# A change to a kernel

A Trainium2 kernel in raw Bass. Each change is traced through the code before it is run; then its result is given, and at the end why.

## The inputs

From the reference program:

~~~python
D_MODEL = 1024
BATCH = 1
SEQ = 512
DEPTH = 1
D_FF = 2816
D_PLE = 256
D_GMLP = D_MODEL
N_SGU_GROUPS = 4
CHUNK = 128
D_POOL = D_MODEL
POOL_WINDOWS = (2, 4, 8, 16)
N_POOL_GROUPS = len(POOL_WINDOWS)
D_IN = 2 * D_GMLP + D_POOL + 2 * D_MODEL
EPS = 1e-6
PLE_DIM = 256
D_MIX = D_MODEL
HEAD_DIM = 64
RMS_EPS = 1e-6
CONV_W = D_MIX // 4
CONV_K = 3
NSA_HEADS = 6
NSA_KV_HEADS = 2
NSA_GROUP = NSA_HEADS // NSA_KV_HEADS
NSA_W = NSA_HEADS * HEAD_DIM
NSA_KV_W = NSA_KV_HEADS * HEAD_DIM
CMP_BLOCK = 32
CMP_STRIDE = 16
SLC_BLOCK = 64
SLC_TOPK = 16
WIN = 512
Q_BLOCK = 128
FORCE_SCORE = 1e4
DIL_PAIRS = ((128, 1), (512, 4), (2048, 16))
DIL_HEADS_PER_PAIR = 2
DIL_HEADS = DIL_HEADS_PER_PAIR * len(DIL_PAIRS)
DIL_W = DIL_HEADS * HEAD_DIM
DIL_BLOCK = 128
IN_SIZES = ((CONV_W,) * 4
            + (NSA_W,) + (NSA_KV_W,) * 6
            + (NSA_HEADS * 3, NSA_W)
            + (DIL_W,) * 4)
D_IN_2 = sum(IN_SIZES)
_drawn_inputs = setup_inputs
def setup_inputs(seed=0):
    out = dict(first_inputs(seed))
    for name, value in second_inputs(seed + 1).items():
        if name != "x":
            out[name + "_2"] = value
    return out
def setup_inputs(seed=0):
    import zlib
    import numpy as np
    out = dict(_drawn_inputs(seed))
    spreads = {}
    factors = {'ffn1_pre_g': 4.346,
     'ffn1_post_g': 6.114,
     'mix_pre_g': 3.965,
     'sgu_norm_g': 23.774,
     'sgu_b': 8.0,
     'pool_scale': 6.094,
     'mix_post_g': 4.649,
     'ffn2_pre_g': 7.28,
     'ffn2_post_g': 8.0,
     'ple_pre_g': 8.0,
     'ple_post_g': 5.193,
     'norm_mix_2': 3.697,
     'conv_b_2': 34.098,
     'cmp_pe_2': 3.257,
     'p_2': 4.297,
     'w_ple_gate_2': 6.116,
     'w_ple_proj_2': 4.275}
    for name, (base, spread) in spreads.items():
        noise = np.random.default_rng([zlib.crc32(name.encode()), seed]).standard_normal(out[name].shape)
        drawn = base * np.exp(spread * noise) if base else spread * noise
        out[name] = __import__('jax').numpy.asarray(drawn.astype(out[name].dtype))
    for name, factor in factors.items():
        out[name] = (out[name] * factor).astype(out[name].dtype)
    return out
~~~

## The kernel

This version passes the check below. Parts that the changes do not touch are left out, as marked.

~~~python
from contextlib import ExitStack
import concourse.bass as bass
from concourse import mybir
F32 = mybir.dt.float32
F32R = mybir.dt.float32r
BF16 = mybir.dt.bfloat16
ALU = mybir.AluOpType
ACT = mybir.ActivationFunctionType
AX = mybir.AxisListType.X
T = 512
D = 1024
FF = 2816
KD = D // 128
NEG = -1.0e30
EPS = 1e-6
NRAW = 3
NSPLIT = 3
AHEAD = 2
COLS = [("ffn1_pre_g", 8), ("ffn1_post_g", 8), ("mix_pre_g", 8), ("sgu_norm_g", 8), ("pool_scale", 8),
        ("mix_post_g", 8), ("ffn2_pre_g", 8), ("ffn2_post_g", 8), ("ple_pre_g", 8), ("ple_post_g", 8),
        ("norm_mix_2", 8), ("norm_final_2", 8), ("conv_w_2", 6), ("conv_b_2", 2)]
class Queue:
    def __init__(self, sem):
        self.sem, self.count, self.items, self.met = sem, 0, [], {}
    def put(self, make, *after, inc=True):
        waits = []
        for tok in flat(after):
            key = tok[0].name
            if self.met.get(key, 0) < tok[1]:
                self.met[key] = tok[1]
                waits.append(tok)
        self.items.append((waits, make, self.sem if inc else None))
        if inc:
            self.count += 1
            return (self.sem, self.count)
        return None
    def run(self, eng):
        for waits, make, sem in self.items:
            for s, v in waits:
                eng.wait_ge(s, v)
            ins = make(eng)
            if sem is not None:
                ins.then_inc(sem, 1)
def flat(toks):
    for t in toks:
        if t is None:
            continue
        if isinstance(t, list):
            yield from flat(t)
        else:
            yield t
def now(*toks):
    last = {}
    for s, v in flat(toks):
        if s.name not in last or last[s.name][1] < v:
            last[s.name] = (s, v)
    return list(last.values())
class Ring:
    def __init__(self, aps):
        self.aps, self.free, self.at = aps, [[] for _ in aps], 0
    def take(self):
        i = self.at % len(self.aps)
        self.at += 1
        return i, self.aps[i], self.free[i]
class Operand:
    def __init__(self, hi, lo, first=0):
        self.hi, self.lo, self.first = hi, lo, first
        n = hi.shape[1]
        self.ready = [[] for _ in range(n)]
        self.war = [[] for _ in range(n)]
        self.part = [[None, None] for _ in range(n)]
def two_blocks(nc, a, out):
    ctx = ExitStack()
    with ctx:
        def sem(name):
            return ctx.enter_context(nc.semaphore(name))
        base, top = 16512, 229344
        place = {"at": base}
        def at(name, shape, dt, offset):
            return nc.alloc_sbuf_tensor_at(name, shape, dt, offset=offset)
        def sb(name, shape, dt):
            n = 1
            for s in shape[1:]:
                n *= s
            n *= 2 if dt == BF16 else 4
            o = place["at"]
            place["at"] = o + (n + 31) // 32 * 32
            assert place["at"] <= top, (name, place["at"] - top)
            return at(name, shape, dt, o), o
        h, _ = sb("h", [128, KD, T], F32)
        xh, _ = sb("xh", [128, KD, T], F32R)
        xl, _ = sb("xl", [128, KD, T], F32R)
        ah, ah_o = sb("ah", [128, KD, T], F32R)
# ... lines 94 to 97 left out
        raw, _ = sb("raw", [128, NRAW, 1024], F32)
        whi, _ = sb("whi", [128, NSPLIT, 1024], F32R)
        wlo, _ = sb("wlo", [128, NSPLIT, 1024], F32R)
        act_t, _ = sb("act_t", [128, 4, T], F32)
        tmp_t, _ = sb("tmp_t", [128, 4, T], F32)
        sq_t, _ = sb("sq_t", [128, 2, T], F32)
        rpre, _ = sb("rpre", [128, T], F32)
        rtok, _ = sb("rtok", [128, 4], F32)
        m_o = place["at"]
        place["at"] += 12 * 1024
        vnt, _ = sb("vnt", [128, 4, 256], F32)
        ident, _ = sb("ident", [128, 128], F32)
        identb, _ = sb("identb", [128, 128], BF16)
        ones, _ = sb("ones", [128, 128], F32)
        cols, _ = sb("cols", [128, 104], F32)
        half, _ = sb("half", [128, 16], F32)
        mcaus, _ = sb("mcaus", [128, 128], BF16)
        mband, _ = sb("mband", [128, 2, 128], BF16)
        md4, _ = sb("md4", [128, 2, 128], BF16)
        md16, _ = sb("md16", [128, 2, 128], BF16)
        mcmp, _ = sb("mcmp", [128, 4, 31], F32)
        eps, _ = sb("eps", [128, 1], F32)
        inv, _ = sb("inv", [128, 16], F32)
        gates, _ = sb("gates", [128, 4, 18], F32)
        mv, _ = sb("mv", [128, 4, 2], F32)
        bnst, _ = sb("bnst", [128, 4, 2, 6], F32)
        lnr, _ = sb("lnr", [128, 4], F32)
        poolw = at("poolw", [128, 4, 2, 256], F32, m_o)
        wst = at("wst", [128, 4, 128], F32, m_o + 8192)
        sgub = at("sgub", [128, 4, 128], F32, m_o + 10240)
        scr = at("scr", [128, 2, T], F32, bl_o)
        emb = at("emb", [128, 4, T], F32, ah_o)
        wsr = at("wsr", [128, 4, 128], F32, bh_o)
        vtok = f[:, :, :].rearrange("p k t -> p (k t)").rearrange("p (i c) -> p i c", i=4)
        cpad = at("cpad", [128, 4, 528], F32, f_o)
        csum = at("csum", [128, 2, 528], F32, f_o + 8448)
        diff = at("diff", [128, KD, T], F32, bl_o)
        prow = at("prow", [128, 4, 256], F32, bh_o + 6 * 2048)
        qn = at("qn", [128, 3, T], F32, bh_o)
        kvn = at("kvn", [128, 4, T], F32, bh_o + 6144)
        dq = at("dq", [128, 3, T], F32, bh_o + 14336)
        dk = at("dk", [128, 3, T], F32, bh_o + 20480)
        cab = at("cab", [128, 2, T], F32, bh_o + 14336)
        cac = at("cac", [128, 2, T], F32, bh_o + 18432)
# ... lines 142 to 149 left out
        w2s = at("w2s", [128, 2, 64], F32, bh_o + 26624 + 5408)
        dv = at("dv", [128, 4, 384], F32, ah_o)
        odil = at("odil", [128, 3, T], F32, m_o)
        nz = at("nz", [128, 3, T], F32, m_o + 6144)
# ... lines 154 to 158 left out
        G = [ctx.enter_context(nc.psum_tensor(f"G{i}", [128, T], F32)) for i in range(4)]
        X = [ctx.enter_context(nc.psum_tensor(f"X{i}", [128, T], F32)) for i in range(4)]
        gfree = [[] for _ in range(4)]
        xfree = [[] for _ in range(4)]
        pe, dve, sca, pool, sp = (Queue(sem(n)) for n in ("s_pe", "s_dve", "s_act", "s_pool", "s_sp"))
# ... lines 164 to 166 left out
        def load(q, dst, src, *after, waits=1):
            n_sem[0] += 1
            s = sem(f"s_ld{n_sem[0]}")
            q.put(lambda e: e.dma_start(dst, src).then_inc(s, 16), *after, inc=False)
            return (s, 16)
        def mm(o, lhs, rhs, start, stop, *after, inc=False):
            return pe.put(lambda e: e.matmul(o, lhs, rhs, start=start, stop=stop), *after, inc=inc)
        def tr(o, i, idn, *after, inc=False):
            return pe.put(lambda e: e.transpose(o, i, idn), *after, inc=inc)
        def act(o, i, fn, *after, **kw):
            return sca.put(lambda e: e.activation(o, i, fn, **kw), *after)
        def copy(q, o, i, *after):
            if q is sca:
                return act(o, i, ACT.Copy, *after)
            return q.put(lambda e: e.tensor_copy(o, i), *after)
        def tt(q, o, i0, i1, op, *after):
            return q.put(lambda e: e.tensor_tensor(o, i0, i1, op), *after)
        def stt(o, i0, s, i1, op0, op1, *after):
            return dve.put(lambda e: e.scalar_tensor_tensor(o, i0, s, i1, op0, op1), *after)
        def ts(q, o, i, s1, s2, op0, op1, *after):
            if s2 is None:
                return q.put(lambda e: e.tensor_scalar(o, i, s1, None, op0), *after)
            return q.put(lambda e: e.tensor_scalar(o, i, s1, s2, op0, op1), *after)
        def red(o, i, op, *after, **kw):
            return dve.put(lambda e: e.tensor_reduce(o, i, AX, op, **kw), *after)
        def rec(o, i, *after):
            return dve.put(lambda e: e.reciprocal(o, i), *after)
        acts = Ring([act_t[:, i, :] for i in range(4)])
        tmps = Ring([tmp_t[:, i, :] for i in range(4)])
        sqs = Ring([sq_t[:, i, :] for i in range(2)])
# ... lines 197 to 201 left out
        def add_units(pieces_of, nk, wid):
            first = len(units)
            for k0 in range(0, nk, 2):
                units.append((pieces_of(k0, min(2, nk - k0)), min(2, nk - k0), wid))
            return (first, nk, wid)
        def plain(w, parts, row0=0):
            def pieces(k0, n):
                o, got = 0, []
                for c0, c1 in parts:
                    src = w[row0 + k0 * 128:row0 + (k0 + n) * 128, c0:c1].rearrange("(k p) c -> p k c", p=128)
                    got.append((0, 128, 0, n, o, c1 - c0, src))
                    o += c1 - c0
                return got
            return pieces
        def send(j):
            pieces, nk, wid = units[j]
            s = j % NRAW
            after = split_done[j - NRAW] if j >= NRAW else []
            v = raw[:, s, 0:nk * wid].rearrange("p (k c) -> p k c", k=nk)
            for p0, p1, k0, n, o, c, src in pieces:
                dst = v[p0:p1, k0:k0 + n, o:o + c] if o is not None else c(v[p0:p1, k0])
                sp.put(lambda e, dst=dst, src=src: e.dma_start(dst, src).then_inc(raw_sem[s], 16), after, inc=False)
                raw_count[s] += 16
            raw_tok.append((raw_sem[s], raw_count[s]))
        def split(j):
            pieces, nk, wid = units[j]
            n = nk * wid
            r, d = j % NRAW, j % NSPLIT
            used = pe_done[j - NSPLIT] if j >= NSPLIT else None
            hi = act(whi[:, d, 0:n], raw[:, r, 0:n], ACT.Copy, raw_tok[j], used)
            lo = tt(dve, wlo[:, d, 0:n], raw[:, r, 0:n], whi[:, d, 0:n].bitcast(F32), ALU.subtract, hi, raw_tok[j], used)
            split_done.append([hi, lo])
        def ahead(n):
            while len(split_done) <= min(n + AHEAD, len(units) - 1) and len(split_done) - NSPLIT < len(pe_done):
                while sent[0] <= min(len(split_done) + NRAW - 1, len(units) - 1):
                    send(sent[0])
                    sent[0] += 1
                split(len(split_done))
        def ahead_one():
            ahead(len(split_done) - AHEAD)
        background = []
        def pump():
            while background:
                try:
                    next(background[0])
                    return
                except StopIteration:
                    background.pop(0)
        def drain_background():
            while background:
                pump()
        halves = (0, 1)
        def packed(m, hf):
            return 2 * hf + m // 2, G[2 * hf + m // 2][:, 256 * (m % 2):256 * (m % 2) + 256]
        def gemm(group, x, tiles, by_token=False, order=None, pumps=(), hooks=None, ks=None, steps=None, parts=None):
            first, nk, wid = group
            done = [None] * tiles
            order = order or list(range(tiles))
            steps = steps or [(ui, None) for ui in range((nk + 1) // 2)]
            for si, (ui, hf) in enumerate(steps):
                u, n = 2 * ui, first + ui
                if hf is None:
                    ahead(n)
                else:
                    while len(split_done) <= n:
                        ahead_one()
                    if si and steps[si - 1][1] is None:
                        ahead_one()
                d = n % NSPLIT
                kn = min(2, nk - u)
                ms = [m for m in order if m // 2 == hf] if by_token and hf is not None else order
                cs = slice(0, T) if by_token or hf is None else slice(256 * hf, 256 * hf + 256)
                tok = None
                for ti, m in enumerate(ms):
                    for kk, th in [(kk, th) for th in (halves if parts is not None and hf is None else (hf,))
                                   for kk in range(kn)]:
                        k = ks[u + kk] if ks else u + kk
                        wv = [w[:, d, kk * wid:(kk + 1) * wid] for w in (whi, wlo)]
                        xv = [v[:, x.first + k, :] for v in (x.hi, x.lo)]
                        ready = x.ready[x.first + k] if hf is None else x.part[x.first + k][hf]
                        for wi, xi in ((0, 0), (0, 1), (1, 0)):
                            s, e = u + kk == 0 and wi + xi == 0, u + kk == nk - 1 and wi == 1
                            b = m
                            lhs, rhs = None if by_token else wv[wi][:, m * 128:(m + 1) * 128], xv[xi]
                            if by_token:
                                o, lhs, rhs = G[m][:, 0:wid], rhs[:, m * 128:(m + 1) * 128], wv[wi]
                            elif parts is not None:
                                b, o = packed(m, th)
                                rhs = rhs[:, 256 * th:256 * th + 256]
                                begin, stop = s and m % 2 == 0, e and m % 2 == 1
                            else:
                                o, rhs = G[m][:, cs], rhs[:, cs]
                            if parts is None:
                                begin, stop = s and (by_token or not hf), e and (by_token or hf is None)
                            inc = (kk == kn - 1 and wi == 1) and (u + kk == nk - 1 or ti == len(ms) - 1)
                            tok = mm(o, lhs, rhs, begin, stop, split_done[n], ready, gfree[b] if begin else None,
                                     inc=inc)
                            if e:
                                done[m] = tok
                                if parts is not None:
                                    parts[m, th] = tok
                    if ti in pumps:
                        pump()
                    if hooks and (si, ti) in hooks:
                        hooks[si, ti]()
                if not any(v == ui for v, _ in steps[si + 1:]):
                    pe_done.append(tok)
            for k in range(nk):
                x.war[x.first + k] = [pe_done[-1]]
            return done
        at_bank = [0]
        def gemm_tile(n):
# ... lines 314 to 327 left out
            return b, t
        def split_tile(i, t, tok, x, k):
            hi = act(x.hi[:, k, :], t, ACT.Copy, tok, x.war[k])
            lo = tt(dve, x.lo[:, k, :], t, x.hi[:, k, :].bitcast(F32), ALU.subtract, hi, x.war[k])
            x.ready[k] = [hi, lo]
            if i is not None:
                tmps.free[i] = [lo]
        XO, AO, BO = Operand(xh, xl), Operand(ah, al), Operand(bh, bl)
        PO = Operand(bh, bl, 4)
        A = a
        plan = {}
        def ffn_units(name, wg, wu, wd):
            for hf, (g0, g1) in enumerate(((0, 6), (6, 11))):
                for g in range(g0, g1):
                    c = g * 256
                    def pieces(k0, n, c=c):
                        return [(0, 128, 0, n, o, 256,
                                 w[k0 * 128:(k0 + n) * 128, c:c + 256].rearrange("(k p) c -> p k c", p=128))
                                for o, w in ((0, wg), (256, wu))]
                    plan[name, "gu", g] = add_units(pieces, KD, 512)
                for c in range(2):
                    plan[name, "dn", hf, c] = add_units(plain(wd, [(c * 512, c * 512 + 512)], g0 * 256),
                                                        2 * (g1 - g0), 512)
        def two(name, w, nk, c0=0):
            for c in range(2):
                plan[name, c] = add_units(plain(w, [(c0 + c * 512, c0 + c * 512 + 512)]), nk, 512)
        def inter(names):
            for c in range(2):
                for name, w, nk, c0 in names:
                    plan[name, c] = add_units(plain(w, [(c0 + c * 512, c0 + c * 512 + 512)]), nk, 512)
        ffn_units("ffn1", A["ffn1_w_gate"][0], A["ffn1_w_up"][0], A["ffn1_w_down"][0])
        win = A["w_in"][0]
        two("v", win, KD, D)
        two("u", win, KD, 0)
        two("c", win, KD, 2 * D)
        inter([("ga", win, KD, 3 * D), ("oa", A["w_out_a"][0], KD, 0)])
        inter([("gb", win, KD, 4 * D), ("ob", A["w_out_b"][0], KD, 0)])
        two("wo", A["w_o"][0], KD)
        ffn_units("ffn2", A["ffn2_w_gate"][0], A["ffn2_w_up"][0], A["ffn2_w_down"][0])
        for name, c in (("pg", 0), ("pp", 0), ("pp", 1), ("pg", 1)):
            w, nk = (A["ple_w_proj"][0], 2) if name == "pp" else (A["ple_w_gate"][0], KD)
            plan[name, c] = add_units(plain(w, [(c * 512, c * 512 + 512)]), nk, 512)
        w2 = A["w_in_2"][0]
        for name, parts in (("dq", [(2578, 2962)]), ("dk", [(2962, 3346)]), ("dv", [(3346, 3730)]),
                            ("vg", [(1792, 1920), (2048, 2194)])):
            plan[name] = add_units(plain(w2, parts), KD, sum(c1 - c0 for c0, c1 in parts))
        def column(*parts):
            o, got = 0, []
            for c0, c1 in parts:
                got.append((0, 128, 0, KD, o, c1 - c0, w2[:, c0:c1].rearrange("(k p) c -> p k c", p=128)))
                o += c1 - c0
            units.append((got, KD, 128))
            return len(units) - 1
        def pair_column(c0, r_):
            return column(*[(c0 + 192 * g + 64 * r_, c0 + 192 * g + 64 * r_ + 64) for g in range(2)])
# ... lines 383 to 392 left out
        def wout_pieces(c0):
            def rows(p0, p1, k, r0):
                return (p0, p1, k, 1, 0, 512, wout2[r0:r0 + p1 - p0, c0:c0 + 512].rearrange("p (k c) -> p k c", k=1))
            def pieces(k0, n):
                got = []
                for i, k in enumerate(out2_k[k0:k0 + n]):
                    if 2 <= k < 5:
                        got += [rows(64 * g, 64 * g + 64, i, 256 + 192 * g + 64 * (k - 2)) for g in range(2)]
                    else:
                        got.append(rows(0, 128, i, k * 128))
                return got
            return pieces
# ... lines 405 to 421 left out
        def col(name, m):
            return cols[:, colat[name] + m:colat[name] + m + 1]
# ... lines 424 to 431 left out
        tmps.free[3] = [k_g]
        def lo(k):
            XO.ready[k] = [stt(XO.lo[:, k, :], h[:, k, :], col("ffn1_pre_g", k), XO.hi[:, k, :].bitcast(F32), ALU.mult,
                               ALU.subtract, XO.ready[k])]
        h_tok = [None] * KD
        for k in range(KD):
# ... lines 438 to 442 left out
            xfree[b] = [h_tok[k]]
            XO.ready[k] = [act(XO.hi[:, k, :], h[:, k, :], ACT.Copy, h_tok[k], k_cols, scale=col("ffn1_pre_g", k))]
            if k:
                lo(k - 1)
            if k in (1, 3, 5):
                split(k // 2)
        lo(KD - 1)
        f_tok = [[t] for _ in range(KD)]
        hs = [h[:, m, :] for m in range(KD)]
        fs = [f[:, m, :] for m in range(KD)]
        def sqrt_soon():
            act(lnr[:, 0:1], eps[:, 0:1], ACT.Sqrt, k_eps)
        class Sums:
            def __init__(self):
                self.acc, self.k_acc = None, None
            def gather(self, tile, tok):
                if self.acc is None:
                    self.ai, self.acc, fr = acts.take()
                    self.k_acc = act(self.acc, tile, ACT.Square, tok, fr)
                    return
                i, s, fr = sqs.take()
                k = act(s, tile, ACT.Square, tok, fr)
                self.k_acc = tt(pool, self.acc, self.acc, s, ALU.add, k, self.k_acc)
                sqs.free[i] = [self.k_acc]
            def gathered(self):
                acts.free[self.ai] = [self.total(self.acc, self.k_acc, True, False)]
            def add(self, tile, tok, last=False, ring=sqs):
                i, s, fr = ring.take()
                ring.free[i] = [self.total(s, act(s, tile, ACT.Square, tok, fr), False, last)]
            def total(self, s, k, first, last, toks=(0, 1, 2, 3), off=0):
                for i in toks:
                    t = mm(X[0][:, i:i + 1], s[:, (i - off) * 128:(i - off + 1) * 128], ones[:, 0:1],
                           first and i == toks[0], last and i == toks[-1], k, k_ones, xfree[0] if first else None,
                           inc=(i == toks[-1]))
                self.t = t
                return t
            def factor(self, toks=(0, 1, 2, 3)):
                r = rtok[:, toks[0]:toks[-1] + 1]
                k = act(r, X[0][:, toks[0]:toks[-1] + 1], ACT.Sqrt, self.t, k_eps, rtok_free[0], bias=eps[:, 0:1],
                        scale=1.0 / D)
                xfree[0] = [k]
                self.rt = rec(r, r, k)
                rtok_free[0] = now(rtok_free, self.rt)
            def diagonal(self, toks=(0, 1, 2, 3)):
                self.si, self.s, fr = tmps.take()
                self.dg = {}
                for i in toks:
                    o, r = self.s[:, i * 128:(i + 1) * 128], rtok[:, i:i + 1]
                    if i % 2:
                        self.dg[i] = act(o, ident[:, :], ACT.Copy, self.rt, fr, scale=r)
                    else:
                        self.dg[i] = ts(dve, o, ident[:, :], r, None, ALU.mult, None, self.rt, fr)
                rtok_free[0] = now(rtok_free, list(self.dg.values()))
            def spread(self, toks=(0, 1, 2, 3), b=1):
                for i in toks:
                    t = mm(X[b][:, i * 128:(i + 1) * 128], ones[:, :], self.s[:, i * 128:(i + 1) * 128], True, True,
                           self.dg[i], xfree[b], inc=(i == toks[-1]))
                tmps.free[self.si] = [t]
                return t
        rtok_free = [None]
        class Stats(Sums):
            def tile(self, m):
                self.gather(hs[m], h_tok[m])
            def hooks(self, before=None):
                def last():
                    acts.free[self.ai] = [self.total(self.acc, self.k_acc, True, True)]
                    self.factor()
                    self.diagonal()
                def end():
                    t = self.spread()
                    self.k = copy(dve, rpre[:, :], X[1][:, :], t)
                    xfree[1] = [self.k]
                if before is None:
                    return {(3, 0): last, (3, 2): end}
                return {**before.then_hooks(), (6, 0): last, (6, 2): end}
        def first_stats():
            st = Stats()
            for m in range(KD):
                st.tile(m)
            st.steps, st.interleave = None, st.hooks()
            return st
        HALVES = ((0, 1), (2, 3))
        class Post(Sums):
            def __init__(self, gain, then):
                Sums.__init__(self)
                self.gain, self.then = gain, then
                self.toks, self.parts, self.done = {}, {}, {}
                self.h, self.hi, self.st = {}, {}, Stats()
            def early(self, j, tok):
                self.gather(fs[j], tok)
                self.toks[j, 0] = self.toks[j, 1] = tok
            def steps(self, n):
                return [(u, None) for u in range(n - 2)] + [(u, hf) for hf in range(2) for u in (n - 2, n - 1)]
            def hooks(self, n, take):
                def part(m, hf):
                    tok = take(m, hf, slice(256 * hf, 256 * hf + 256), self.done[m | 1, hf])
                    self.toks[4 + m, hf] = tok
                    ring = sqs if m < 2 else acts
                    i, s, fr = ring.take()
                    k = act(s[:, 0:256], fs[4 + m][:, 256 * hf:256 * hf + 256], ACT.Square, tok, fr)
                    ring.free[i] = None
                    self.parts[m, hf] = (ring, i, s, k)
                def two_parts(m, hf):
                    part(m - 1, hf)
                    part(m, hf)
                def ready():
                    self.k_r = [self.spread(HALVES[0]), None]
                    self.update(0, 0)
                return {(n - 1, 1): lambda: two_parts(1, 0), (n - 1, 3): lambda: two_parts(3, 0),
                        (n, 1): lambda: self.sums(0), (n + 1, 0): ready, (n + 1, 1): lambda: two_parts(1, 1),
                        (n + 1, 3): lambda: two_parts(3, 1)}
            def sums(self, hf):
                toks = HALVES[hf]
                t = self.total(self.acc, self.k_acc, True, False, toks)
                if hf:
                    acts.free[self.ai] = [t]
                for m in range(4):
                    ring, i, s, k = self.parts[m, hf]
                    ring.free[i] = [self.total(s, k, False, m == 3, toks, toks[0])]
                self.factor(toks)
                self.diagonal(toks)
            def update(self, m, hf):
                c = slice(256 * hf, 256 * hf + 256)
                k = stt(fs[m][:, c], fs[m][:, c], self.gain(m), X[1 + hf][:, c], ALU.mult, ALU.mult, self.k_r[hf],
                        self.toks[m, hf], k_half)
                xfree[1 + hf] = [k]
                k = self.h[m, hf] = tt(dve, hs[m][:, c], hs[m][:, c], fs[m][:, c], ALU.add, k, h_tok[m])
                self.hi[m, hf] = act(XO.hi[:, m, c], hs[m][:, c], ACT.Copy, k, k_cols, XO.war[m],
                                     scale=col(self.then, m))
                if hf:
                    h_tok[m] = now(self.h[m, 0], k)
                    f_tok[m] = h_tok[m]
                    self.st.tile(m)
            def low(self, m, hf):
                c = slice(256 * hf, 256 * hf + 256)
                k = stt(XO.lo[:, m, c], hs[m][:, c], col(self.then, m), XO.hi[:, m, c].bitcast(F32), ALU.mult,
                        ALU.subtract, self.hi[m, hf], XO.war[m])
                XO.part[m][hf] = [k]
                if hf:
                    XO.ready[m] = now(XO.part[m][0], k)
            def end(self):
                for m in range(1, 5):
                    self.update(m, 0)
                    self.low(m - 1, 0)
                    if m == 2:
                        ahead_one()
                st = self.st
                st.steps = [(u, hf) for hf in range(2) for u in range(3)] + [(3, None)]
                st.interleave = st.hooks(self)
                return st
            def then_hooks(self):
                def first():
                    self.sums(1)
                    self.update(5, 0)
                    self.low(4, 0)
                def second():
                    self.k_r[1] = self.spread(HALVES[1], 2)
                    for m in (6, 7):
                        self.update(m, 0)
                        self.low(m - 1, 0)
                    self.low(7, 0)
                def third():
                    ahead_one()
                    for m in range(6):
                        self.update(m, 1)
                        if m:
                            self.low(m - 1, 1)
                def fourth():
                    ahead_one()
                    for m in (6, 7):
                        self.update(m, 1)
                        self.low(m - 1, 1)
                    self.low(7, 1)
                return {(0, 1): first, (1, 0): second, (1, 1): third, (4, 0): fourth}
        def ffn(name, st, post_n, then, pumps=()):
            hid = lambda i: (AO, i) if i < 8 else (BO, i - 8)
            toks = [None] * KD
            post = Post(lambda m: half[:, 8 * post_n + m:8 * post_n + m + 1], then)
            for hf, (g0, g1) in enumerate(((0, 6), (6, 11))):
                for g in range(g0, g1):
                    done = gemm(plan[name, "gu", g], XO, 4, order=[0, 2, 1, 3],
                                **(dict(hooks=st.interleave, steps=st.steps) if g == 0 else dict(pumps=pumps)))
                    for p in range(2):
                        si, s, fr = acts.take()
                        k = tt(dve, s, G[p][:, :], rpre[:, :], ALU.mult, st.k, done[p], fr)
                        gfree[p] = [k]
                        k1 = act(s, s, ACT.Silu, k)
                        i, t, fr = tmps.take()
                        k = tt(dve, t, G[2 + p][:, :], rpre[:, :], ALU.mult, done[2 + p], fr)
                        gfree[2 + p] = [k]
                        k = tt(pool, t, t, s, ALU.mult, k1, k)
                        acts.free[si] = [k]
                        split_tile(i, t, k, *hid(2 * (g - g0) + p))
                nk = 2 * (g1 - g0)
                both = Both(AO, BO, nk)
                for c in range(2):
                    if hf and c:
                        sqrt_soon()
                        def take(m, h_, cs, tok):
                            b, o = packed(m, h_)
                            gfree[b] = [tt(dve, fs[4 + m][:, cs], o, fs[4 + m][:, cs], ALU.add, tok, toks[4 + m])]
                            return gfree[b][0]
                        gemm(plan[name, "dn", hf, c], both, 4, steps=post.steps(g1 - g0), parts=post.done,
                             hooks=post.hooks(g1 - g0, take))
                        continue
                    done = gemm(plan[name, "dn", hf, c], both, 4)
                    for m in range(4):
                        j = 4 * c + m
                        if hf == 0:
                            toks[j] = act(fs[j], G[m][:, :], ACT.Copy, done[m], f_tok[j])
                        else:
                            toks[j] = tt(dve, fs[j], G[m][:, :], fs[j], ALU.add, done[m], toks[j])
                            post.early(j, toks[j])
                        gfree[m] = [toks[j]]
                both.close()
            return post.end()
        class Both:
            def __init__(self, p, q, n):
                self.p, self.q, self.n, self.first = p, q, n, 0
                self.ready = p.ready + q.ready
                self.part = [[r, r] for r in self.ready]
                self.war = [None] * 16
                self.hi, self.lo = Pair(p.hi, q.hi), Pair(p.lo, q.lo)
            def close(self):
                for k in range(self.n):
                    (self.p if k < 8 else self.q).war[k % 8] = self.war[k]
        class Pair:
            def __init__(self, p, q):
                self.p, self.q = p, q
            def __getitem__(self, at):
                return self.p[at] if at[1] < 8 else self.q[:, at[1] - 8, :]
# ... lines 674 to 736 left out
        st = ffn("ffn1", first_stats(), 0, "mix_pre_g", pumps=(3,))
# ... lines 738 to 752 left out
        for i in range(4):
            k_ln[i] = ts(dve, vtok[:, i, :], vtok[:, i, :], mv[:, i, 0:1], lnr[:, i:i + 1], ALU.subtract, ALU.mult,
                         k_lr, v_tok[i])
        def sgu(j, si, u, k_u):
            b = 1 + j % 2
            for i in range(4):
# ... lines 759 to 830 left out
        y_tok = [None] * KD
        def gate_tiles(gname, c, st, **kw):
            done = gemm(plan[gname, c], XO, 4, pumps=() if kw else (1, 3), **kw)
            drain_background()
            sg = []
            for m in range(4):
                si, s, fr = acts.take()
                if st:
                    k = tt(dve, s, G[m][:, :], rpre[:, :], ALU.mult, st.k, done[m], fr)
                    gfree[m] = [k]
                    k = act(s, s, ACT.Sigmoid, k)
                else:
                    k = act(s, G[m][:, :], ACT.Sigmoid, done[m], fr)
                    gfree[m] = [k]
                sg.append((si, s, k))
            return sg
        def gated(gname, oname, x, use, st, hooks=({}, {}), soon=False):
            for c in range(2):
                sg = gate_tiles(gname, c, st, **(dict(hooks=hooks[c]) if hooks[c] else {}))
# ... lines 850 to 863 left out
        def use_a(j, ps, s, toks):
            y_tok[j] = tt(dve, fs[j], ps, s, ALU.mult, toks, k_cend, k_sgu)
            return y_tok[j]
        def use_b(j, ps, s, toks):
            ti, t, fr = tmps.take()
            k0 = tt(dve, t, ps, s, ALU.mult, toks, fr)
            k = tt(pool, t, t, fs[j], ALU.add, k0, y_tok[j])
            f_tok[j] = [k]
            tmps.free[ti] = None
            later.append(lambda: split_tile(ti, t, k, AO, j))
            return k0
        gated("ga", "oa", AO, use_a, st)
        gated("gb", "ob", BO, use_b, st)
        post = Post(lambda m: col("mix_post_g", m), "ffn2_pre_g")
        done = gemm(plan["wo", 0], AO, 4)
        for m in range(4):
            gfree[m] = [copy(dve, fs[m], G[m][:, :], done[m], f_tok)]
            post.early(m, gfree[m][0])
        sqrt_soon()
        def take_o(m, h_, cs, tok):
            b, o = packed(m, h_)
            gfree[b] = [copy(dve, fs[4 + m][:, cs], o, tok, f_tok)]
            return gfree[b][0]
        AO.part = [[r, r] for r in AO.ready]
        gemm(plan["wo", 1], AO, 4, steps=post.steps(4), parts=post.done, hooks=post.hooks(4, take_o))
        st = post.end()
        def embed(k_p, *after):
            for k in range(2):
                for i in range(4):
                    t = tr(X[3][:, i * 128:(i + 1) * 128], prow[:, i, k * 128:(k + 1) * 128], ident[:, :],
                           k_p, xfree[3], inc=(i == 3))
                ti, s, fr = tmps.take()
                kc = copy(dve, s, X[3][:, :], t, fr)
                xfree[3] = [kc]
                PO.war[4 + k] = now(*after)
                split_tile(ti, s, kc, PO, 4 + k)
                yield
            BO.war[6] = BO.war[7] = [t]
        k_p = load(pool, prow[:, :, :], A["p"][0, 0].rearrange("(i p) c -> p i c", p=128), now(BO.war))
        background.append(embed(k_p, now(BO.war)))
        st = ffn("ffn2", st, 1, "ple_pre_g", pumps=(3,))
        post = Post(lambda m: col("ple_post_g", m), "norm_mix_2")
        sg = gate_tiles("pg", 0, st, hooks=st.interleave, steps=st.steps)
        k_e = [None] * 4
        for c in range(2):
            done = gemm(plan["pp", c], PO, 4)
            for m in range(4):
                if c:
                    k_e[m] = act(emb[:, m, :], G[m][:, :], ACT.Copy, done[m], now(AO.war))
                    gfree[m] = [k_e[m]]
                else:
                    si, s, k = sg[m]
                    gfree[m] = [tt(dve, fs[m], G[m][:, :], s, ALU.mult, k, done[m], f_tok)]
                    acts.free[si] = gfree[m]
                    post.early(m, gfree[m][0])
        def take_p(m, h_, cs, tok):
            ti, s, fr = tmps.take()
            b, o = packed(m, h_)
            gfree[b] = [tt(dve, s[:, cs], o, rpre[:, cs], ALU.mult, tok, st.k, fr)]
            k = act(s[:, cs], s[:, cs], ACT.Sigmoid, gfree[b])
            k = tt(dve, fs[4 + m][:, cs], emb[:, m, cs], s[:, cs], ALU.mult, k, k_e[m], f_tok)
            tmps.free[ti] = [k]
            return k
        gemm(plan["pg", 1], XO, 4, steps=post.steps(4), parts=post.done, hooks=post.hooks(4, take_p))
        AO.war = [now(AO.war, list(post.toks.values())) for _ in range(KD)]
        st = post.end()
        k_b2 = now(PO.war, BO.war, AO.war)
        def store(done, dst, *after, scale=None):
            got = []
            for m, d in enumerate(dst):
                got.append(stt(d, G[m][:, :], scale[m] if scale else 1.0, rpre[:, :], ALU.mult, ALU.mult, st.k, done[m],
                               *after))
                gfree[m] = [got[-1]]
            return got
        k_dq = store(gemm(plan["dq"], XO, 3, hooks=st.interleave, steps=st.steps), [dq[:, m, :] for m in range(3)], k_b2,
                     scale=[0.125] * 3)
        k_dk = store(gemm(plan["dk"], XO, 3), [dk[:, m, :] for m in range(3)], k_b2)
        done = gemm(plan["dv"], XO, 4, by_token=True)
        k_dv = []
        for i in range(4):
            k_dv.append(act(dv[:, i, :], G[i][:, 0:384], ACT.Copy, done[i], k_b2, st.rt, scale=rtok[:, i:i + 1]))
            gfree[i] = [k_dv[i]]
        ptrs = Ring([ptr[:, i, :] for i in range(3)])
        prbs = Ring([prb[:, i, :] for i in range(4)])
        for r_ in (ptrs, prbs):
            r_.free = [now(f_tok) for _ in r_.aps]
        n_stat = [0]
        k_stat = [pool.put(lambda e: e.memset(stat[:, :], 0.0), f_tok)]
        def stats(n):
            o = n_stat[0]
            n_stat[0] += n
            assert o + n <= 256
            return stat[:, o:o + n]
        class Bank:
            def __init__(self, ap, free, i):
                self.ap, self.of, self.i = ap, free, i
            @property
            def free(self):
                return self.of[self.i]
            @free.setter
            def free(self, toks):
                self.of[self.i] = toks
# ... lines 966 to 969 left out
        def turn(name, banks):
            turns[name] += 1
            return banks[turns[name] % len(banks)]
# ... lines 973 to 985 left out
        def turn_p(pi, p, nb, k, q):
            bank = turn("t", t_banks)
            for b in range(nb):
                t = tr(bank.ap[:, b * 128:(b + 1) * 128], p[:, b * 128:(b + 1) * 128], ident[:, :], k, bank.free,
                       inc=(b == nb - 1))
            prbs.free[pi] = [t]
            ti, o, fr = ptrs.take()
            kc = copy(q, o[:, 0:nb * 128], bank.ap[:, 0:nb * 128], t, fr)
            bank.free = [kc]
            return ti, o, kc
# ... lines 996 to 1014 left out
            def combine(s):
                st = state[s]
                nM, r_ = st["s"][:, 0:1], st["s"][:, 1:2]
                k = red(nM, st["nm"], ALU.min, [p[3] for p in st["p"]])
                k = act(st["w"], st["nm"], ACT.Exp, k, bias=nM, scale=-1.0)
                k = tt(dve, st["dw"], st["den"], st["w"], ALU.mult, k)
                k = red(r_, st["dw"], ALU.add, k)
                k = rec(r_, r_, k)
                k = ts(dve, st["w"], st["w"], r_, None, ALU.mult, None, k)
                st["k"] = [ts(dve, p[1], p[1], st["w"][:, gi:gi + 1], None, ALU.mult, None, k)
                           for gi, p in enumerate(st["p"])]
# ... lines 1026 to 1140 left out
            def scores(n):
                r_, i, g, b = items[n]
                nm, den = stats(1), stats(1)
                sl = slice(64 * g, 64 * g + 64)
                state[n] = (den, *qk(qn[sl, r_, :], kvn[sl, 2 + b, :], 0, i, [(128 * i, 128, mcaus[:, :])], nm, den,
                                     k_q, k_kv))
            def scale(n):
                r_, i, g, b = items[n]
                den, pi, p, nb, k = state[n]
                c = (g * 3 + r_) * 3 + 1 + b
                k = rec(den, den, k)
                scaled[n] = ts(dve, p, p, den, gates[:, i, c:c + 1], ALU.mult, ALU.mult, k, k_gt)
            def coarse(n):
                r_, _, g, _ = items[n]
                bank = turn("t", t_banks)
                for i in range(4):
                    t = tr(bank.ap[0:31, i * 128:(i + 1) * 128], pcmp[:, i * 6 + g * 3 + r_, 0:31], ident[:, :],
                           k_pc[0], bank.free, inc=(i == 3))
                pct_tok[g] = copy(sca, sq_t[0:31, g, :], bank.ap[0:31, :], t, pct_free[g])
                bank.free = [pct_tok[g]]
# ... lines 1161 to 1202 left out
        def attention():
            yield from dilated()
            yield from compress()
            yield from sparse()
        background.append(attention())
        done = gemm(plan["vg"], XO, 4, by_token=True, pumps=(1, 3))
# ... lines 1209 to 1218 left out
        def store_tile(n, dst, *after, scale=1.0):
            b, t = gemm_tile(n)
            gfree[b] = [stt(dst, G[b][:, :], scale, rpre[:, :], ALU.mult, ALU.mult, st.k, t, *after)]
            return gfree[b][0]
# ... lines 1223 to 1273 left out
        class Final(Sums):
            def __init__(self):
                Sums.__init__(self)
                self.gained = []
            def tile(self, j):
                if j < 4:
                    self.gather(hs[j], h_tok[j])
                else:
                    self.add(hs[j], h_tok[j], j == KD - 1, sqs if j < 6 else acts)
                self.gained.append(ts(dve if j == KD - 1 else pool, fs[j], hs[j], col("norm_final_2", j), None, ALU.mult,
                                      None, h_tok[j], k_att))
            def hooks(self):
                return {(3, 0): self.gathered}
        last = Final()
        def use_p2(j, ps, s, tk):
            ti, t, fr = tmps.take()
            k0 = tt(dve, t, ps, s, ALU.mult, tk, fr)
            h_tok[j] = tt(dve if j > 5 else pool, hs[j], hs[j], t, ALU.add, k0, h_tok[j], XO.ready[j])
            tmps.free[ti] = [h_tok[j]]
            last.tile(j)
            return k0
# ... lines 1295 to 1314 left out
        def _(e):
            sp.run(e)
            e.wait_ge(s_out, 16 * KD)
        @block.gpsimd
        def _(e):
            pool.run(e)
        @block.vector
        def _(e):
            dve.run(e)
        @block.scalar
        def _(e):
            sca.run(e)
        @block.tensor
        def _(e):
            pe.run(e)
_INS = ["x", "p", "ffn1_pre_g", "ffn1_w_gate", "ffn1_w_up", "ffn1_w_down", "ffn1_post_g", "mix_pre_g", "w_in",
# ... lines 1331 to 1334 left out
_OUTS = [((1, 512, 1024), "float32")]
def kernel(**inputs):
# ... lines 1337 to 1342 left out
    for name in _INS:
        v = _np.ascontiguousarray(inputs[name])
        arrays[f"in_{name}_dram"] = v
        args[name] = nc.dram_tensor(f"in_{name}_dram", v.shape, _mybir.dt.from_np(v.dtype), kind="ExternalInput").ap()
    outs = []
    for i, (shape, dtype) in enumerate(_OUTS):
        dt = _mybir.dt.from_np(_np.dtype(dtype))
        outs.append(nc.dram_tensor(f"out_{i}_dram", shape, dt, kind="ExternalOutput").ap())
# ... lines 1351 to 1354 left out
~~~

## The check

Each version is built for the chip and then run in the instruction-level simulator with its race detector on. The run must end, and the outputs must be finite and agree with the reference within bounds. A version can fail by a data race, a semaphore race, a deadlock, NaN or inf, wrong values, a read of memory that it has not written, or a refusal by the build. The simulator fills memory that was never written with NaN and refuses most reads of bytes that still belong to an earlier tile.

## Change 1, to the kernel above

~~~diff
--- before.py
+++ after.py
@@ -126,7 +126,6 @@
         wst = at("wst", [128, 4, 128], F32, m_o + 8192)
         sgub = at("sgub", [128, 4, 128], F32, m_o + 10240)
         scr = at("scr", [128, 2, T], F32, bl_o)
-        emb = at("emb", [128, 4, T], F32, ah_o)
         wsr = at("wsr", [128, 4, 128], F32, bh_o)
         vtok = f[:, :, :].rearrange("p k t -> p (k t)").rearrange("p (i c) -> p i c", i=4)
         cpad = at("cpad", [128, 4, 528], F32, f_o)
@@ -265,7 +264,7 @@
                 else:
                     while len(split_done) <= n:
                         ahead_one()
-                    if si and steps[si - 1][1] is None:
+                    if parts is not None and hf == 0 and (si == 0 or steps[si - 1][1] is None):
                         ahead_one()
                 d = n % NSPLIT
                 kn = min(2, nk - u)
@@ -364,7 +363,7 @@
         inter([("gb", win, KD, 4 * D), ("ob", A["w_out_b"][0], KD, 0)])
         two("wo", A["w_o"][0], KD)
         ffn_units("ffn2", A["ffn2_w_gate"][0], A["ffn2_w_up"][0], A["ffn2_w_down"][0])
-        for name, c in (("pg", 0), ("pp", 0), ("pp", 1), ("pg", 1)):
+        for name, c in (("pg", 0), ("pp", 0), ("pg", 1), ("pp", 1)):
             w, nk = (A["ple_w_proj"][0], 2) if name == "pp" else (A["ple_w_gate"][0], KD)
             plan[name, c] = add_units(plain(w, [(c * 512, c * 512 + 512)]), nk, 512)
         w2 = A["w_in_2"][0]
@@ -526,39 +525,41 @@
             def __init__(self, gain, then):
                 Sums.__init__(self)
                 self.gain, self.then = gain, then
-                self.toks, self.parts, self.done = {}, {}, {}
+                self.toks, self.done, self.k_half = {}, {}, [None, None]
                 self.h, self.hi, self.st = {}, {}, Stats()
             def early(self, j, tok):
                 self.gather(fs[j], tok)
                 self.toks[j, 0] = self.toks[j, 1] = tok
             def steps(self, n):
-                return [(u, None) for u in range(n - 2)] + [(u, hf) for hf in range(2) for u in (n - 2, n - 1)]
+                return [(u, None) for u in range(n - 2)] + [(u, hf) for hf in halves for u in range(max(n - 2, 0), n)]
             def hooks(self, n, take):
                 def part(m, hf):
                     tok = take(m, hf, slice(256 * hf, 256 * hf + 256), self.done[m | 1, hf])
                     self.toks[4 + m, hf] = tok
-                    ring = sqs if m < 2 else acts
-                    i, s, fr = ring.take()
-                    k = act(s[:, 0:256], fs[4 + m][:, 256 * hf:256 * hf + 256], ACT.Square, tok, fr)
-                    ring.free[i] = None
-                    self.parts[m, hf] = (ring, i, s, k)
+                    c = slice(256 * hf, 256 * hf + 256)
+                    i, s, fr = sqs.take()
+                    k = act(s[:, 0:256], fs[4 + m][:, c], ACT.Square, tok, fr)
+                    self.k_half[hf] = tt(pool, self.acc[:, c], self.acc[:, c], s[:, 0:256], ALU.add, k, self.k_acc,
+                                         self.k_half[hf])
+                    sqs.free[i] = [self.k_half[hf]]
                 def two_parts(m, hf):
                     part(m - 1, hf)
                     part(m, hf)
                 def ready():
                     self.k_r = [self.spread(HALVES[0]), None]
                     self.update(0, 0)
+                if n == 1:
+                    return {(0, 1): lambda: two_parts(1, 0), (0, 3): lambda: two_parts(3, 0),
+                            (1, 1): lambda: two_parts(1, 1),
+                            (1, 3): lambda: [two_parts(3, 1), self.sums(0), ready()]}
                 return {(n - 1, 1): lambda: two_parts(1, 0), (n - 1, 3): lambda: two_parts(3, 0),
-                        (n, 1): lambda: self.sums(0), (n + 1, 0): ready, (n + 1, 1): lambda: two_parts(1, 1),
+                        (n, 3): lambda: self.sums(0), (n + 1, 1): lambda: [two_parts(1, 1), ready()],
                         (n + 1, 3): lambda: two_parts(3, 1)}
             def sums(self, hf):
                 toks = HALVES[hf]
-                t = self.total(self.acc, self.k_acc, True, False, toks)
+                t = self.total(self.acc, self.k_half[hf], True, True, toks)
                 if hf:
                     acts.free[self.ai] = [t]
-                for m in range(4):
-                    ring, i, s, k = self.parts[m, hf]
-                    ring.free[i] = [self.total(s, k, False, m == 3, toks, toks[0])]
                 self.factor(toks)
                 self.diagonal(toks)
             def update(self, m, hf):
@@ -902,30 +903,25 @@
         k_p = load(pool, prow[:, :, :], A["p"][0, 0].rearrange("(i p) c -> p i c", p=128), now(BO.war))
         background.append(embed(k_p, now(BO.war)))
         st = ffn("ffn2", st, 1, "ple_pre_g", pumps=(3,))
+        PO.part = [[r, r] for r in PO.ready]
         post = Post(lambda m: col("ple_post_g", m), "norm_mix_2")
-        sg = gate_tiles("pg", 0, st, hooks=st.interleave, steps=st.steps)
-        k_e = [None] * 4
         for c in range(2):
-            done = gemm(plan["pp", c], PO, 4)
-            for m in range(4):
-                if c:
-                    k_e[m] = act(emb[:, m, :], G[m][:, :], ACT.Copy, done[m], now(AO.war))
-                    gfree[m] = [k_e[m]]
-                else:
+            sg = gate_tiles("pg", c, st, **({} if c else dict(hooks=st.interleave, steps=st.steps)))
+            if c == 0:
+                done = gemm(plan["pp", 0], PO, 4)
+                for m in range(4):
                     si, s, k = sg[m]
                     gfree[m] = [tt(dve, fs[m], G[m][:, :], s, ALU.mult, k, done[m], f_tok)]
                     acts.free[si] = gfree[m]
                     post.early(m, gfree[m][0])
+        sqrt_soon()
         def take_p(m, h_, cs, tok):
-            ti, s, fr = tmps.take()
+            si, s, k = sg[m]
             b, o = packed(m, h_)
-            gfree[b] = [tt(dve, s[:, cs], o, rpre[:, cs], ALU.mult, tok, st.k, fr)]
-            k = act(s[:, cs], s[:, cs], ACT.Sigmoid, gfree[b])
-            k = tt(dve, fs[4 + m][:, cs], emb[:, m, cs], s[:, cs], ALU.mult, k, k_e[m], f_tok)
-            tmps.free[ti] = [k]
-            return k
-        gemm(plan["pg", 1], XO, 4, steps=post.steps(4), parts=post.done, hooks=post.hooks(4, take_p))
-        AO.war = [now(AO.war, list(post.toks.values())) for _ in range(KD)]
+            gfree[b] = [tt(dve, fs[4 + m][:, cs], o, s[:, cs], ALU.mult, k, tok, f_tok)]
+            acts.free[si] = gfree[b]
+            return gfree[b][0]
+        gemm(plan["pp", 1], PO, 4, steps=post.steps(1), parts=post.done, hooks=post.hooks(1, take_p))
         st = post.end()
         k_b2 = now(PO.war, BO.war, AO.war)
         def store(done, dst, *after, scale=None):
~~~

### Trace

1. The hunks in order:
   - The `emb` alias at `ah_o` goes.
   - `gemm`: the extra `ahead_one()` is now taken only with `parts`, at `hf == 0`, at step 0 or after a full-width step.
   - `plan`: `pg 1` now precedes `pp 1`.
   - `Post`: `self.parts` goes and `self.k_half` comes. `steps` allows n = 1. `part` squares into `sqs` and Pool adds into a half of `self.acc`. Hook places move, and `sums` makes one total.
   - The PLE section: `PO.part` is set, and `gate_tiles` runs for both c. `take_p` multiplies PSUM by `sg[m]` from the `acts` ring. The `emb` store and the `AO.war` extension go.

2. `emb`. Does any reader remain? Its writer `k_e[m] = act(emb[...])` and its reader in the old `take_p` are both removed. The removed `AO.war` line protected those reads against `dv`, which also lies at `ah_o`. What remains on `ah` is FFN2's matmul reads, and `both.close()` records these in `AO.war`, which `k_b2` takes. Closed.

3. The `ahead_one` condition. Can `while len(split_done) <= n: ahead_one()` spin for ever?
   - Call the `pp 1` unit n. The last unit of `pg 1` is n-1, and its `ahead(n-1)` leaves at most n+2 splits while `pe_done` holds n-1.
   - At step 0 of `pp 1`, `pe_done` holds n. `ahead_one()` tests n+2-3 < n, which is true, so unit n+2 is split and waits on `pe_done[n-1]`, which exists.
   - `Post.end` at m == 2 then splits n+3, since n < n+1. `dq` needs n+1, n+2 and n+3 in its half steps, and all three are there.
   - `send(j)` needs `split_done[j-3]`. `sent[0] <= len(split_done)+2` gives an index of at most len-1. Closed.

4. `plan` order. The calls run `pg 0`, `pp 0`, `pg 1`, `pp 1`, then `dq`, which matches the unit order, so `pe_done` stays indexed by unit. Closed.

5. `steps(1)` and its hooks. `range(n - 2)` is empty, and `range(max(-1, 0), 1)` gives unit 0, so the steps are (0,0) and (0,1).
   - With nk = 2, each tile gets an increment at its last product. `done[m | 1, hf]` is set once tiles 1 and 3 are traced, and the hooks at ti 1 and 3 read it there.
   - Banks: `packed` gives G0, G1 for half 0 and G2, G3 for half 1. `begin` falls on even m, and the odd tile's first product finds clear bits and overwrites, as the Trainium skill's page on PSUM says of two groups in one bank with disjoint columns.
   - `gfree[b]` holds the DVE read of `pg 1`'s bank. Closed.

6. `PO.part`. Are `PO.ready[4]` and `PO.ready[5]` set before the copy? `embed` yields twice and is pumped at `pumps=(3,)` in each of four units of every FFN2 group with g > 0. It is therefore finished inside the first such group, and `PO.part` takes the final lists. Closed.

7. `Post.part` and `sums` for the FFN and `wo` posts.
   - `k_half[0]` is complete after the hook at (n-1, 3), and `sums(0)` comes at (n, 3).
   - `k_half[1]` is complete at (n+1, 3), and `sums(1)` comes in the next gemm's `first`.
   - Each `sqs` slot is freed by the Pool add. Pool adds SBUF tiles only, so its lack of a PSUM port does not matter.
   - `total(..., True, True, toks)` reads `self.acc` at `i * 128` with off 0, which is right for a full-width accumulator. Nothing else takes `acts` between `early` and `sums(1)` there. Closed for those two users.

8. The PLE post. Does something take `acts` while `self.acc` is live? The ring is `acts = Ring([act_t[:, i, :] for i in range(4)])`, four slots. Let `gate_tiles("pg", 0)` take slots a, a+1, a+2, a+3 (mod 4).
   - c = 0, m = 0: DVE reads slot a, `acts.free[si] = gfree[m]` frees it, and `post.early(0, ...)` calls `gather`, whose `self.ai, self.acc, fr = acts.take()` takes the fifth slot in turn, which is a again. `acc` lives in slot a.
   - `early` 1 to 3 square into `sqs`, and Pool adds into slot a. `acts.free[a]` is unchanged and still holds only the DVE token of m = 0. `sums(1)`, far later, is the first line to set it.
   - c = 1: `gate_tiles("pg", 1)` takes a+1, a+2, a+3, and for m = 3 slot a. So `sg[3]` and `post.acc` are the same 2 KiB per partition.

9. Does a wait order the DVE write of `sg[3]` after the Pool adds? The write is `k = tt(dve, s, G[m][:, :], rpre[:, :], ALU.mult, st.k, done[m], fr)`.
   - `fr` is the old DVE token. `done[3]` is a PE token of `pg 1`, and PE waits on splits and on `gfree`, which come from ScalarE and DVE.
   - ScalarE waits on Pool only through `sqs.free`. Tile 1 uses one `sqs` slot, tile 2 the other, and tile 3 waits for tile 1's add. The adds of tiles 2 and 3 are awaited by no other engine until `part`.
   - Pool's read-modify-write of slot a for tile 3 and DVE's write of slot a are therefore unordered.

10. The conflict continues in `pp 1`. `part(0, 0)` has Pool write `self.acc[:, 0:256]`, which is slot a. `take_p(3, 0)` on DVE later reads `s[:, 0:256]` of `sg[3]`, the same bytes, waiting on the sigmoid token, the PE token and `f_tok`, none of which is a Pool token. ScalarE's sigmoid on slot a does precede the Pool write, through the square that Pool waits for, but the DVE read is unordered with it. A second pair thus has no order on any schedule.

11. Values: `sg[3]` destroys the sum of squares of tiles 0 to 3, and Pool adds squares to sigmoids. Even a benign timing gives a wrong RMS factor. No cycle of waits arises from this, because the missing token only removes a wait.

12. Weighing: the ring wraps onto the live accumulator, which is certain from the printed takes. The unordered Pool and DVE accesses to one slot of `act_t` are met first, at the write of `sg[3]` in `pg 1`, and the race detector should report them. Wrong values would follow only if it did not. The other hunks hold. The forecast is a data race on the accumulator's slot.

Verdict before the run: it fails with a data race (chance of passing: 3 in 100).

### Result

The version failed with a data race.

~~~text
RaceCondition: Single-core race (core 0)
WRITE(act_t_60) without proper synchronization with prior op WRITE(act_t_60) which is Pool instruction #191, but this WRITE is only synchronized with Pool instructions through #189.
Prior Instruction I-1507 :  PL TensorTensor wait:S[s_pool]>=181 out=[dt.float32@act_t_60_set+1536:[[2048, 128], [1, 512]]] in=[dt.float32@act_t_60_set+1536:[[2048, 128], [1, 512]], dt.float32@sq_t_62_set+512:[[1024, 128], [1, 512]]] op=AluOpType.add  update:S[s_pool]++1
Current Instruction I-3431 : DVE TensorTensor wait:S[s_pe]>=435 out=[dt.float32@act_t_60_set+1536:[[2048, 128], [1, 512]]] in=[dt.float32@G3_set:[[512, 128], [1, 512]], dt.float32@rpre_63_set:[[512, 128], [1, 512]]] op=AluOpType.mult  update:S[s_dve]++1
~~~

## Trying a fix

Steps 8 and 9 found it. I-3431 is DVE's `sg[3]` write from G3; I-1507, Pool #191, is the tile 3 add. DVE knows Pool only through #189, tile 1's add. Offset 1536 is slot 3 of `act_t`. `pg 1` needs gate slots apart from the live accumulator; `tmps` has four.

~~~diff
--- before.py
+++ after.py
@@ -831,10 +831,10 @@
         pools = [pooled(gi) for gi in range(4)]
         y_tok = [None] * KD
-        def gate_tiles(gname, c, st, **kw):
+        def gate_tiles(gname, c, st, ring=acts, **kw):
             done = gemm(plan[gname, c], XO, 4, pumps=() if kw else (1, 3), **kw)
             drain_background()
             sg = []
             for m in range(4):
-                si, s, fr = acts.take()
+                si, s, fr = ring.take()
                 if st:
                     k = tt(dve, s, G[m][:, :], rpre[:, :], ALU.mult, st.k, done[m], fr)
@@ -907,5 +907,5 @@
         post = Post(lambda m: col("ple_post_g", m), "norm_mix_2")
         for c in range(2):
-            sg = gate_tiles("pg", c, st, **({} if c else dict(hooks=st.interleave, steps=st.steps)))
+            sg = gate_tiles("pg", c, st, **(dict(ring=tmps) if c else dict(hooks=st.interleave, steps=st.steps)))
             if c == 0:
                 done = gemm(plan["pp", 0], PO, 4)
@@ -920,5 +920,5 @@
             b, o = packed(m, h_)
             gfree[b] = [tt(dve, fs[4 + m][:, cs], o, s[:, cs], ALU.mult, k, tok, f_tok)]
-            acts.free[si] = gfree[b]
+            tmps.free[si] = gfree[b]
             return gfree[b][0]
         gemm(plan["pp", 1], PO, 4, steps=post.steps(1), parts=post.done, hooks=post.hooks(1, take_p))
~~~

The accumulator keeps its `acts` slot alone until `sums(1)`, while `pg 1`'s four gates fill `tmps`. The next printed `tmps` taker is `diagonal` in `sums(0)`, after `two_parts(3, 1)`, so every gate's second-half read is already its slot's free token. No space is added, and `ring` stays out of `kw`, so the pumps are unchanged. The remaining risk is a second fault hidden behind this one, in the moved hooks or the split order. Chance of passing: 86 in 100.

The patched version passed the check.

The pass confirms that the gates of `pg 1` and the live accumulator can be kept apart by ring; the patched version was not run on a chip. This cures the fault and gives up nothing of the change but the use of `acts` for `pg 1`'s gates. `gather` still leaves an old token in `acts.free[self.ai]` while the accumulator is live, so a later wrap of `acts` before `sums(1)` would meet it again. That the two Pool numbers belong to tiles 1 and 3 is likely, not printed.

## Why change 1 failed

Two values may use the same bytes of a ring slot only if the later one's first write there is ordered after the earlier one's last use of them. The message reports the part of this that concerns the earlier write: DVE's write is not ordered after Pool's.

Before the change, `pg 1`'s gates used `tmps`. Its hooks did take four `acts` slots for squares, and the last take, in `part(3, 1)`, also wrapped onto the accumulator's slot. It wrote only columns 0 to 255 there, after `sums(0)` had read them, while `sums(1)` reads columns 256 to 511.

A chip would be harmed by the code's own logic: two live values share one buffer, so at least one of them is spoiled whatever the timing (not run).

The trace in hindsight. The forecast of a data race was right, and steps 8 and 9 decided it.

Step 8 is false in "`sums(1)`, far later, is the first line to set it": `take_p(3, 0)` sets that entry earlier through `acts.free[si] = gfree[b]`, though after the colliding take.

Step 9's "ScalarE waits on Pool only through `sqs.free`" holds for these three adds but not generally: in `ffn`, `split_tile` gives ScalarE a Pool token.

The patched version removes step 10's second pair too, since the buffers differ. Its pass supports the closings in steps 3, 5 and 6, within the simulator. Steps 8 and 9 rest on printed lines; step 2 also assumes that no left-out line uses `emb`.

To carry over. When a change adds takes from a ring, count the takes made while a long-lived slot is held. If the ring wraps to that slot, check that the new write is ordered after the last use of the bytes it overwrites, through the slot's `free` entry or through another wait.
